# A change to a kernel

A Trainium2 kernel in raw Bass. Each change is traced through the code before it is run; then its result is given, and at the end why.

## The inputs

From the reference program:

~~~python
D_MODEL = 2048
BATCH = 1
SEQ = 256
DEPTH = 1
CHUNK = 64
N_MIXERS = 2
N_RWKV = (DEPTH + N_MIXERS - 1) // N_MIXERS
N_MAMBA = DEPTH // N_MIXERS
RWKV_HEAD = 64
RWKV_HEADS = D_MODEL // RWKV_HEAD
LORA_DECAY = 96
LORA_ICLR = 96
LORA_VALUE = 64
LORA_GATE = 256
GN_EPS = 64e-5
SSM_INNER = 2 * D_MODEL
SSM_HEAD = 64
SSM_HEADS = SSM_INNER // SSM_HEAD
SSM_GROUPS = 8
SSM_HPG = SSM_HEADS // SSM_GROUPS
SSM_STATE = 128
SSM_CONV = 4
SSM_BC = SSM_GROUPS * SSM_STATE
SSM_CONV_DIM = SSM_INNER + 2 * SSM_BC
SSM_PROJ = SSM_INNER + SSM_CONV_DIM + SSM_HEADS
FFN_HIDDEN = 5504
FFN_CONV = 3
RMS_EPS = 1e-6
N_MOD = 6
ATTN_WIDTH = D_MODEL // 2
HEAD_DIM = 64
N_Q_HEADS = ATTN_WIDTH // HEAD_DIM
N_KV_HEADS = 2
GROUP = N_Q_HEADS // N_KV_HEADS
KV_WIDTH = N_KV_HEADS * HEAD_DIM
WINDOW = 128
BLOCK = 128
RNN_WIDTH = D_MODEL - ATTN_WIDTH
RNN_HEAD_DIM = 128
N_RNN_HEADS = RNN_WIDTH // RNN_HEAD_DIM
MIX_WIDTH = ATTN_WIDTH + RNN_WIDTH
D_FF = 4 * D_MODEL
EPS = 1e-6
def setup_inputs(seed=0):
    out = dict(first_inputs(seed))
    for name, value in second_inputs(seed + 1).items():
        if name != "x":
            out[name + "_2"] = value
    return out
def setup_inputs(seed=0):
    import zlib
    import numpy as np
    out = dict(_drawn_inputs(seed))
    spreads = {}
    factors = {'rwkv_w1': 3.418,
     'rwkv_w2': 3.391,
     'rwkv_a0': 2.79,
     'rwkv_ln_b': 8.0,
     'ffn_conv_b': 8.0,
     'rnn_lb_logits_2': 8.0,
     'rnn_norm_gain_2': 2.827,
     'attn_sinks_2': 2.728,
     'attn_out_gain_2': 3.177}
    for name, (base, spread) in spreads.items():
        noise = np.random.default_rng([zlib.crc32(name.encode()), seed]).standard_normal(out[name].shape)
        drawn = base * np.exp(spread * noise) if base else spread * noise
        out[name] = jnp.asarray(drawn.astype(out[name].dtype))
    for name, factor in factors.items():
        out[name] = (out[name] * factor).astype(out[name].dtype)
    return out
~~~

## The kernel

This version passes the check below. Parts that the changes do not touch are left out, as marked.

~~~python
from contextlib import ExitStack
import numpy as np
import concourse.bass as bass
from concourse import mybir
ALU = mybir.AluOpType
ACT = mybir.ActivationFunctionType
AX = mybir.AxisListType.X
F32 = mybir.dt.float32
FR = mybir.dt.float32r
U32 = mybir.dt.uint32
P = 128
T = 256
# ... lines 13 to 15 left out
NF = FFN // P
PROJ = 5376
NP_ = PROJ // P
DFF = 8192
# ... lines 20 to 25 stand in the diff
ADA_BANK = (2, 3, 2) + (7,) * 9
ROW_BANKS = ((0, 1), (4, 7))
EARLY = 32
MASKED = 5
VEC_FIELDS = [
    ("c", 16), ("ada_b", 96), ("ada_table", 96), ("norm_mix_pre", 16), ("norm_mix_post", 16),
    ("norm_ffn_pre", 16), ("norm_ffn_post", 16), ("rwkv_mu", 96), ("rwkv_w0", 16), ("rwkv_a0", 16),
    ("rwkv_k_k", 16), ("rwkv_k_a", 16), ("rwkv_r_k", 16), ("rwkv_ln_w", 16), ("rwkv_ln_b", 16),
# ... lines 34 to 37 left out
CST_FIELDS = [("ident", 128), ("ones", 128), ("blk", 128), ("gmask", 128), ("lmask", 384), ("istack", 64),
# ... lines 39 to 51 left out
class Steps:
    def __init__(self, sem, names):
        self.sem, self.n = sem, len(names)
        self.place = {name: i + 1 for i, name in enumerate(names)}
    def __call__(self, b, name):
        return self.sem, b * self.n + self.place[name]
# ... lines 58 to 72 left out
def two_blocks(nc, A):
    ctx = ExitStack()
    with ctx:
        def sem(name):
            return ctx.enter_context(nc.semaphore("s_" + name))
# ... lines 78 to 129 left out
        for tiles in p_groups:
            runs = []
            for tile in tiles:
                if runs and tile == sum(runs[-1]):
                    runs[-1] = (runs[-1][0], runs[-1][1] + 1)
                else:
                    runs.append((tile, 1))
            segs.append(runs)
# ... lines 138 to 140 left out
        for q in range(4):
            segs = [[(i, 4)] for i in range(16 * q, 16 * q + 16, 4)]
            f1 = plan_gemm(A["w_up_2"][0], segs, list(range(ND)))
            g_m.append((f1, plan_gemm(A["w_down_2"][0], quads, list(range(16 * q, 16 * q + 16)))))
        stream = []
        for piece in range(4):
            stream += plan_ada(piece)
        stream[30:30] = flat(g_r)[1:2]
        stream[28:28] = flat(g_r)[0:1]
        rest = [x for piece in range(4, 12) for x in plan_ada(piece)]
# ... lines 151 to 160 stand in the diff
                for ci, c in enumerate(chunks):
                    stream += [c] + ([rest.pop(0)] if rest and ci > 1 else [])
        stream += flat(g_p)
        end_p = len(stream)
        stream += flat(g_o2)
        for f1, f2 in g_m:
            stream += flat(f1) + flat(f2)
        end_m = len(stream)
        place = {c["number"]: i for i, c in enumerate(stream) if c["kind"] == "w"}
# ... lines 170 to 186 left out
        s_ada, s_adamm, s_mod = sem("ada"), sem("adamm"), sem("mod")
        s_bar = sem("bar")
        s_sc, s_bt, s_ga, s_gb = sem("sc"), sem("bt"), sem("ga"), sem("gb")
        s_sq, s_sp, s_sqmm, s_rt, s_rst = sem("sq"), sem("sp"), sem("sqmm"), sem("rt"), sem("rst")
# ... lines 191 to 193 left out
        s_rs, s_xn, s_pm, s_pg, s_um = sem("rs"), sem("xn"), sem("pm"), sem("pg"), sem("um")
# ... lines 195 to 201 left out
        s_ps, s_at = sem("ps"), sem("at")
        s_out, s_pn = sem("out"), sem("pn")
        aP = Steps(sem("aP"), "z a n bt0 bt1 g0 g1 g2 g3 bb bv".split())
        aA = Steps(sem("aA"), "kk sq s1 a1 lg pp pm cu rs kp0 bkt0 bkt1 uv1".split())
# ... lines 206 to 212 stand in the diff
        tA = Steps(sem("tA"), [f"q{lv}" for lv in range(6)])
        sP = Steps(sem("sP"), "u0 t0 s0 y0 u1 t1 s1 y1 u2 t2 s2 y2 u3 t3 y3".split())
        sA = Steps(sem("sA"), "r0 r1 r2 r3 y1".split())
        sV = Steps(sem("sV"), "u0 stt0 sd0 st0 u1 stt1 sd1 st1 u2 stt2 sd2 u3".split())
        halves_of = [f"L{n}_{i}" for n in range(8) for i in range(2)]
        gP = Steps(sem("gP"), "d0 d1 L0_0 L0_1 it0 it1".split() + halves_of[2:]
                   + "o0 o1 n0 o2 n1 o3 n2 n3 b0 b1 b2 b3".split())
        gA = Steps(sem("gA"), "lb f q g cq1 ck1 it0 it1".split()
                   + [f"{x}{n}" for n in range(2, 7) for x in ("cq", "ck")] + "L5_0 L5_1 cq7 ck7".split()
                   + "L6_0 L6_1 L7_0 L7_1 sq0 sq1 sq2 sq3 rt".split())
        gV = Steps(sem("gV"), "lb0 lb2 lb3 lbr lb4 lb5 ff ky fq e1 d0 d1 q1 k1".split()
                   + [x for n in range(MASKED) for x in (f"L{n}_0", f"L{n}_1", f"e{n + 2}", f"q{n + 2}", f"k{n + 2}")]
                   + "q7 k7 og0 og1 og2 og3 rs rc fin0 fin1 fin2 fin3".split())
        hP = Steps(sem("hP"), "sc tr av".split())
        hA = Steps(sem("hA"), "ex pr pt".split())
# ... lines 228 to 233 stand in the diff
        for gm in [g_r, g_k, g_v, g_o] + [x for p in g_f for x in p] + [g_p, g_o2] + [x for p in g_m for x in p]:
            for g, chunks in enumerate(gm.groups):
                for ch in chunks:
# ... lines 237 to 242 left out
        V = sb(ctx, "V", [P, NVEC])
        C = sb(ctx, "C", [P, NCST])
        MOD = sb(ctx, "MOD", [P, 96])
        BT = sb(ctx, "BT", [P, 96])
# ... lines 247 to 249 left out
        OMKA = GB
        RST = sb(ctx, "RST", [P, T])
        MX = sb(ctx, "MX", [P, 4, T])
        XX = sb(ctx, "XX", [P, 4, T])
# ... lines 254 to 256 left out
        banks = [pair_wt[:, 0, :], pair_wt[:, 1, :], pair_q[:, 0, :], pair_q[:, 1, :]]
# ... lines 258 to 295 left out
        sets = [{n: sb(st_s, f"{n}{q}", shape) for n, shape in (
# ... lines 297 to 303 left out
        Y1s = [MX[:, 2 * q:2 * q + 2, :].rearrange("p i t -> p (i t)") for q in range(2)]
        Y2 = XX[:, 0:2, :].rearrange("p i t -> p (i t)")
# ... lines 306 to 349 left out
        def vec(name, j=0, n=None):
            at, size = VOFF[name]
            return V[:, at + j:at + j + (size - j if n is None else n)]
# ... lines 353 to 355 left out
        ident, ones, blk = cst("ident"), cst("ones"), cst("blk")
# ... lines 357 to 459 left out
        READER = {"z": (aA, "s1"), "a": (aA, "a1"), "n": (aV, "max"), "bt0": (aA, "bkt0"),
                  "bt1": (aA, "bkt1"), "g0": (aV, "gm0"), "g1": (aV, "gm1"), "g2": (aV, "gm2"), "g3": (aV, "gm3"),
                  "bb": (aV, "bo"), "bv": (aA, "uv1"), "v": (zA, "lg"),
                  "g": (zV, "out")}
        side_bank, side_before, read_by = {}, {}, []
# ... lines 465 to 474 stand in the diff
                    side_bank[key] = banks[6 + u % 2]
                    side_before[key] = read_by[u - 2] if u > 1 else None
                    steps, step = READER[name]
                    read_by.append(steps(b, step))
# ... lines 479 to 530 left out
        for (a, a_end), (f1, f2) in zip(thirds, g_f):
            for g, chunks in enumerate(f1.groups):
                i0 = a + 2 * g
                f_uses.append((i0, min(2, a_end - i0)))
        ring_of = [("a", 0, end_r, None), ("s", end_r, end_s, (s_bar, 4)), ("b", end_s, end_p, (s_bar, 8)),
                   ("d", end_p, end_m, (s_tile, g_p.tile_end))]
        def tag_of(i):
            return next(tag for tag, lo, hi, _ in ring_of if lo <= i < hi)
        def acc_of(tag, piece):
            return ACC[tag][:, 0 if tag == "b" else piece % 2, :]
        slot_of, landed, seen = [], [], [0] * RAWN
        for tag, lo, hi, _ in ring_of:
            for i in range(lo, hi):
                slot = (i - lo) % DEPTH[tag]
                slot_of.append(slot)
                seen[slot] += 16 * len(stream[i]["parts"])
                landed.append((s_raw[slot], seen[slot]))
        def sync_program(sp):
            for tag, lo, hi, free in ring_of:
                if free and tag != "b":
# ... lines 551 to 557 stand in the diff
                        sp.wait_ge(*aG(7, "zu"))
                    if tag == "b" and i == lo + 1:
                        sp.wait_ge(*tA(7, "q5"))
                    if tag == "b" and i == lo + 2:
                        sp.wait_ge(*free)
                    if i >= lo + DEPTH[tag]:
                        old = stream[i - DEPTH[tag]]
                        if old["kind"] == "ada":
                            sp.wait_ge(s_ada, ada_done(old["number"]))
                            if old["number"] < EARLY:
                                sp.wait_ge(s_adp, old["number"] + 1)
                        else:
                            sp.wait_ge(s_wl, old["number"] + 1)
                    for dst, src in stream[i]["parts"]:
                        sp.dma_start(dst(RAW[tag], slot_of[i]), src).then_inc(s_raw[slot_of[i]], 16)
            for q in range(4):
                sp.wait_ge(s_xn, 3 * ND + 4 * q + 4)
                sp.dma_start(A["out"][:, 4 * q:4 * q + 4, :], X[:, 4 * q:4 * q + 4, :]).then_inc(s_out, 16)
            sp.wait_ge(s_out, 64)
        def tensor_program(pe):
            tally = Tally()
            at = [0]
            last7 = [None]
            def take7():
                if last7[0] is not None:
                    pe.wait_ge(*last7[0])
            def early_half(i):
                item = stream[i]
                piece, kc = item["piece"], item["kc"]
                if kc == 0 and piece == 1:
                    take7()
# ... lines 589 to 591 left out
                for m in range(2):
                    mm = pe.matmul(banks[ROW_BANKS[piece % 2][m]][0:1, :], SC[:, 2 * kc + 1:2 * kc + 2],
                                   RAW["a"][:, slot_of[i], 1024 + m * 512:1536 + m * 512], start=(kc == 0), stop=False,
                                   skip_group_check=True)
                mm.then_inc(s_adp, 1)
            def early_rows(piece):
                pe.wait_ge(s_ada, ada_done(8 * piece + 7))
                for m in range(2):
                    mm = pe.matmul(banks[ROW_BANKS[piece % 2][m]][0:1, :], ones[:, 0:1],
                                   acc_of("a", piece)[:, m * 512:m * 512 + 512], start=False, stop=True,
                                   skip_group_check=True)
                mm.then_inc(s_row, 1)
            def early_column(piece):
                pe.wait_ge(s_rowc, piece + 1)
                if piece == 2:
                    pe.wait_ge(s_mod, 1)
# ... lines 608 to 610 left out
                mm.then_inc(s_adamm, 1)
                if piece == 3:
                    last7[0] = (s_mod, 4)
            def low_rank(j):
                for which, lw, outs in ((0, LW1, [(5, 0, 0, 96)]), (1, LA1, [(5, T, 0, 96)]),
# ... lines 616 to 618 left out
                    for b, z, o, m in outs:
                        mm = pe.matmul(banks[b][0:m, z:z + T], lw[:, j, o:o + m], R[:, n % 4, :],
                                       start=(j == 0 and z == 0), stop=(j == ND - 1), skip_group_check=True)
                    mm.then_inc(s_lora, 1)
            def walk_to(end):
                while at[0] < end:
                    item, tag = stream[at[0]], tag_of(at[0])
                    at[0] += 1
                    if item["kind"] == "ada" and item["number"] < EARLY:
                        early_half(at[0] - 1)
# ... lines 629 to 640 stand in the diff
                if j == 0:
                    take7()
                if j < n_pair[stage]:
                    pe.wait_ge(s_sp, pair_at_[stage] + j // 2 + 1)
                else:
                    pe.wait_ge(s_sq, sq_at[stage] + j + 1)
                pe.matmul(banks[7][:, 0:T], ones, XX[:, (xx_at[stage] + j) % 4, :], start=(j == 0),
                          stop=(j >= n - 2 if j < n_pair[stage] else j == n - 1),
                          skip_group_check=True).then_inc(s_sqmm, 1)
                if square_done(stage, j)[1] == sum_end[stage]:
                    last7[0] = (s_rt, rms_no[stage] + 1)
# ... lines 652 to 660 left out
            def gemm(gm, acts, ready, limit, stage=None, hook=None):
                for g, chunks in enumerate(gm.groups):
                    nt = n_tiles(gm, g)
                    for ci, ch in enumerate(chunks):
# ... lines 665 to 668 left out
                        def high(kk_, k, t, half):
# ... lines 670 to 673 left out
                            pe.matmul(banks[tile_bank[i]][:, z:z + T], WH[tag][:, w, o:o + P],
                                      acts(k)[:, z:z + T], start=(k == 0 and half == 0), stop=False,
                                      skip_group_check=True)
# ... lines 677 to 717 left out
            def side(r):
                b = r + 1 if r < 7 else None
                e = r - 2 if r > 1 else None
                if b is not None:
                    s, j0 = sets[b % 3], 2 * b
                    AR, BO = s["AR"], s["BO"]
# ... lines 724 to 735 left out
                if b is not None:
                    pe.wait_ge(*aA(b, "sq"))
                    pe.matmul(take("a", b, "n")[:, :], blk, kp[:, :], start=True, stop=True).then_inc(aP.sem, 1)
                yield
                if e is not None:
# ... lines 741 to 748 stand in the diff
                        mm = pe.matmul(bank[:, m:m + 1], ACC["s"][:, piece % 2, m * P:(m + 1) * P], ones[:, 0:1],
                                       start=True, stop=True)
                    mm.then_inc(s_adamm, 1)
# ... lines 752 to 780 left out
                if b is not None:
                    pe.wait_ge(*aV(b, "bo1"))
                    pe.matmul(take("a", b, "bb")[:, :], blk, BO[:, :], start=True, stop=True).then_inc(aP.sem, 1)
# ... lines 784 to 790 left out
            def stage_t(b):
                GM, QS = sets[b % 3]["GM"], QSS[b % 2]
# ... lines 793 to 795 left out
                for lv in range(6):
# ... lines 797 to 803 left out
                    if lv == 0:
                        for n, (m, u0) in enumerate(QUADRANTS):
                            eye = istack[64 - u0:128 - u0, :]
                            pe.matmul(pair_at(pair_q, m, 64 - u0), eye, eye, start=n in (0, 1, 8, 9), stop=False,
                                      skip_group_check=True)
# ... lines 809 to 827 left out
            def stage_s(b):
                s = sets[b % 3]
                AR, GM, BKT, UV, QS = s["AR"], s["GM"], s["BKT"], s["UV"], QSS[b % 2]
# ... lines 831 to 834 left out
                for c in range(4):
# ... lines 836 to 871 left out
                    for i in range(2):
                        for h in range(2):
                            k = slice(64 * h, 64 * h + 64)
                            mm = pe.matmul(yv[k, i, c, :], UV[:, 2 * i + cp, par, k],
                                           GM[:, 2 * (i * 4 + c) + h, 64:128], start=(i == 0), stop=(c == 0),
                                           skip_group_check=True)
                    if c:
                        for i in range(2):
                            mm = pe.matmul(yv[:, i, c, :], SD[:, i, :], AR[:, i * 4 + c, 64:128], start=False, stop=True,
                                           skip_group_check=True)
# ... lines 882 to 1088 left out
        def scalar_program(act):
# ... lines 1090 to 1108 left out
            def root(stage):
                act.wait_ge(s_sqmm, sum_end[stage])
                act.activation(rst(stage), banks[7][:, 0:T], ACT.Sqrt, scale=1.0 / (P * n_sq[stage]),
                               bias=cst("eps")).then_inc(s_rt, 1)
# ... lines 1113 to 1130 left out
            def residual(stage, gm, first):
# ... lines 1132 to 1134 left out
                for j in range(12, ND):
                    act.activation(R[:, j, :], R[:, j, :], ACT.Copy, scale=GB[:, j:j + 1]).then_inc(s_rs, 1)
            def raw_norm(stage, behind, dst, gain, first):
                for j in range(ND):
# ... lines 1139 to 1141 left out
                    act.activation(dst(j)[:, 0:T], X[:, j, :], ACT.Copy, scale=vec(gain, j, 1)).then_inc(s_xh, 1)
# ... lines 1143 to 1182 left out
            def prenorm(stage, dst, scale, bias, first):
                for j in range(ND):
# ... lines 1185 to 1188 left out
                    act.activation(MX[:, i, :], MX[:, i, :], ACT.Identity, scale=scale(j),
                                   bias=bias(j)).then_inc(s_pn, 1)
                    act.wait_ge(s_pn, j + 1)
                    act.activation(dst(j)[:, 0:T], MX[:, i, :], ACT.Copy).then_inc(s_xh, 1)
            def side(r):
                b = r + 1 if r < 7 else None
                e = r - 2 if r > 1 else None
                if b is not None:
                    s, j0 = sets[b % 3], 2 * b
                    BKT, UV = s["BKT"], s["UV"]
# ... lines 1199 to 1206 left out
                    for i in range(2):
                        a = act.activation(b2(sig)[:, i, :], a_bank(b, "z")[:, i * T:(i + 1) * T], ACT.Sigmoid,
                                           bias=vec("rwkv_w0", j0 + i, 1))
                    a.then_inc(aA.sem, 1)
                    act.wait_ge(*aP(b, "a"))
                    for i in range(2):
                        a = act.activation(b2(a_)[:, i, :], a_bank(b, "a")[:, i * T:(i + 1) * T], ACT.Sigmoid,
                                           bias=vec("rwkv_a0", j0 + i, 1))
                    a.then_inc(aA.sem, 1)
                yield
                if e is not None:
                    act.wait_ge(*sA(e, "y1"))
                    act.activation(Y2, Y1s[e % 2], ACT.Square).then_inc(zA.sem, 1)
                if b is not None:
                    act.wait_ge(*aV(b, "max"))
                    act.activation(kp[:, :], kp[:, :], ACT.Ln).then_inc(aA.sem, 1)
                    act.activation(pp[:, :], cum[:, :], ACT.Exp, scale=-KAPPA).then_inc(aA.sem, 1)
                    act.wait_ge(*aG(b, "pm"))
                    act.activation(pm[:, :], pm[:, :], ACT.Exp, scale=-KAPPA).then_inc(aA.sem, 1)
                    act.activation(cum[:, :], cum[:, :], ACT.Exp, scale=KAPPA).then_inc(aA.sem, 1)
                    act.wait_ge(*aA(b, "lg"))
                    act.activation(sig[:, :], kp[:, :], ACT.Exp, scale=-0.5).then_inc(aA.sem, 1)
                    act.wait_ge(*aA(b, "rs"))
                    for i in range(2):
                        a = act.activation(b2(kp)[:, i, :], b2(a_)[:, i, :], ACT.Identity,
                                           scale=vec("rwkv_k_a", j0 + i, 1), bias=OMKA[:, j0 + i:j0 + i + 1])
# ... lines 1233 to 1235 left out
                if e is not None:
                    act.wait_ge(*zP(e, "v"))
                    act.activation(Y2, e_bank(e, "v")[:, :], ACT.Ln, scale=1.0 / 64, bias=cst("eps_head")).then_inc(
                        zA.sem, 1)
                    act.wait_ge(*zA(e, "lg"))
# ... lines 1241 to 1254 stand in the diff
                        act.wait_ge(*sP(b - 3, "y3"))
                    for gg in range(2):
                        act.wait_ge(*aP(b, f"bt{gg}"))
                        act.activation(BKT[:, 4 * gg:4 * gg + 4, :], b4(a_bank(b, f"bt{gg}")),
# ... lines 1259 to 1276 left out
            def stage_s(b):
# ... lines 1278 to 1287 left out
                if b > 1:
                    act.wait_ge(*zV(b - 2, "out"))
                act.activation(Y1s[b % 2], Y_BANK[:, :], ACT.Copy).then_inc(sA.sem, 1)
                yield
            def heads():
                for n in range(66):
                    h = n // 4
                    sl = h % 2
                    if n % 4 == 0 and h < 16:
# ... lines 1297 to 1302 left out
                        act.activation(sm[:, 4:6], sm[:, 0:2], ACT.Exp,
                                       bias=vec("attn_sinks_2", h, 1)).then_inc(hA.sem, 1)
                    if n % 4 == 1:
                        if h < 16:
# ... lines 1307 to 1309 left out
                            act.activation(SS[:, sl, 128:384], SS[:, sl, 128:384], ACT.Copy,
                                           scale=sm[:, 7:8]).then_inc(hA.sem, 1)
# ... lines 1312 to 1320 left out
            def gained(j):
                act.wait_ge(s_nm, nm_at["at"] + j + 1)
                act.activation(R[:, j, :], MX[:, (mx_at["at"] + j) % 4, :], ACT.Copy,
                               scale=vec("attn_out_gain_2", j, 1)).then_inc(s_h, 1)
# ... lines 1325 to 1437 left out
            def h_tile(j):
                act.wait_ge(s_gb, 1 + j // 8)
                act.wait_ge(s_nm, nm_at["x"] + j + 1)
                act.activation(HV[:, j, 1:T + 1], MX[:, mx_no("x", j) % 4, :], ACT.Identity, scale=GA[:, j:j + 1],
                               bias=MOD[:, j:j + 1]).then_inc(s_h, 1)
# ... lines 1443 to 1499 left out
            for f1, f2 in g_f:
                for g, chunks in enumerate(f1.groups):
# ... lines 1502 to 1513 left out
                    for t in range(2 * nt):
# ... lines 1515 to 1517 left out
                        act.activation(CVR[:, u, :], UT[:, u, 2:T + 2], ACT.Identity,
                                       scale=V[:, cwo + 172 + tile:cwo + 172 + tile + 1],
                                       bias=V[:, cbo + tile:cbo + tile + 1]).then_inc(s_cv, 1)
# ... lines 1521 to 1571 left out
        def vector_program(dve):
            tally = Tally()
            at = [0]
            unread = []
            def ada_finish(now=None):
                while unread and (now is None or unread[0][1] + 3 <= now):
# ... lines 1578 to 1585 stand in the diff
                j = 2 * kc + k
                src = RAW[tag][:, slot_of[i], k * 1024:(k + 1) * 1024]
                dve.wait_ge(*landed[i])
                if j:
                    dve.wait_ge(s_ada, ada_half_no(stream[i]["number"], k) - 1)
                    dve.scalar_tensor_tensor(out=acc, in0=src, scalar=SC[:, j:j + 1], in1=acc, op0=ALU.mult,
                                             op1=ALU.add).then_inc(s_ada, 1)
                else:
                    if piece > 1:
                        dve.wait_ge(s_adamm, piece if tag == "b" else piece - 1)
                    dve.tensor_scalar(acc, src, SC[:, j:j + 1], None, ALU.mult).then_inc(s_ada, 1)
            def walk_to(end):
                while at[0] < end:
                    i = at[0]
                    item, slot, tag = stream[i], slot_of[i], tag_of(i)
# ... lines 1601 to 1642 left out
            def evac_to(dst):
                def evac(gm, g):
                    for t in range(n_tiles(gm, g)):
                        i, d = gm.base[g] + t, dst(gm, g, t)
                        dve.wait_ge(s_evh, tally.up("evh"))
                        dve.tensor_tensor(d, banks[tile_bank[i]][:, T:2 * T], d, ALU.add).then_inc(s_ev, 1)
                return evac
            def accumulate(gm, g, first, end):
                for t in range(first, end):
                    i, d = gm.base[g] + t, to_r(gm, g, t)
                    dve.wait_ge(s_tile, i + 1)
                    dve.tensor_tensor(d, banks[tile_bank[i]][:, 0:T], d, ALU.add).then_inc(s_acc, 1)
                    dve.wait_ge(s_acc, tally.up("acc"))
                    dve.tensor_tensor(d, banks[tile_bank[i]][:, T:2 * T], d, ALU.add).then_inc(s_ev, 1)
            def mixed(dst, j, which, xu):
                col = VOFF["rwkv_mu"][0] + 16 * which + j
                dve.scalar_tensor_tensor(out=dst, in0=XX[:, xu % 4, :], scalar=V[:, col:col + 1],
                                         in1=HV[:, j, 1:T + 1], op0=ALU.mult, op1=ALU.add).then_inc(s_mix, 1)
# ... lines 1661 to 1688 left out
            def first_gain(half):
                z = slice(8 * half, 8 * half + 8)
                dve.wait_ge(s_mod, 2 * half + 2)
                dve.tensor_scalar(GA[:, z], MOD[:, 16 + 8 * half:24 + 8 * half], 1.0, None, ALU.add).then_inc(s_ga, 1)
                dve.wait_ge(s_ga, half + 1)
                dve.tensor_tensor(GA[:, z], GA[:, z], vec("norm_mix_pre", 8 * half, 8), ALU.mult).then_inc(s_gb, 1)
# ... lines 1695 to 1705 left out
            def residual(stage, lo=None, first=None):
                rms(stage)
                for jj in range(8 + (2 if lo else 1)):
# ... lines 1709 to 1714 left out
                    if 0 < jj < 9:
                        dve.wait_ge(s_pm, pm_at[stage] + jj)
                        x = X[:, 2 * jj - 2:2 * jj, :]
                        dve.tensor_tensor(x, MX[:, (u - 2) % 4:(u - 2) % 4 + 2, :], x, ALU.add).then_inc(s_xn, 2)
# ... lines 1719 to 1750 left out
            def side(r):
# ... lines 1752 to 1754 left out
                if e is not None:
                    y, k0 = Y1s[e % 2], 2 * e
                if b is not None:
                    s, j0 = sets[b % 3], 2 * b
                    AR, GM, BO, DM, DC = s["AR"], s["GM"], s["BO"], s["DM"], s["DC"]
                    dve.wait_ge(*aA(b, "s1"))
                    for i in range(2):
                        d = dve.tensor_tensor_scan(b2(cum)[:, i, :], M64, b2(sig)[:, i, :], 0.0, ALU.mult, ALU.add)
# ... lines 1763 to 1774 left out
                    dve.tensor_tensor(AR[:, :, 64:128], R[:, j0:j0 + 2, :].rearrange("p i (c t) -> p (i c) t", c=4),
                                      b8(pp), ALU.mult).then_inc(aV.sem, 1)
                yield
# ... lines 1778 to 1785 stand in the diff
                yield
                if b is not None:
                    dve.wait_ge(*aA(b, "pm"))
# ... lines 1789 to 1794 left out
                        dve.wait_ge(*aP(b - 1, "g3"))
                    dve.tensor_tensor(bkv[:, :, 1:3, :], halves(sig), halves(cum), ALU.mult).then_inc(aV.sem, 1)
                    dve.wait_ge(*aG(b, "kp"))
# ... lines 1798 to 1808 stand in the diff
                    for i in range(2):
                        d = dve.scalar_tensor_tensor(out=b2(BO)[:, i, :], in0=R[:, j0 + i, :],
                                                     scalar=vec("rwkv_r_k", j0 + i, 1), in1=b2(kp)[:, i, :],
# ... lines 1812 to 1821 left out
                if e is not None:
                    dve.wait_ge(*zP(e, "g"))
                    dve.wait_ge(*zV(e, "add"))
                    dve.tensor_tensor(R[:, k0:k0 + 2, :], b2(e_bank(e, "g")), b2(y), ALU.mult).then_inc(zV.sem, 1)
# ... lines 1826 to 1830 left out
            def stage_t(b):
                wide = istack[:, None, None, :].to_broadcast([P, 2, 4, 64])
                for lv in range(6):
# ... lines 1834 to 1837 left out
                    if lv == 0:
                        dve.wait_ge(*tV(b, "w0"))
                        dve.tensor_tensor(two4(TS), two4(WS), wide, ALU.add).then_inc(tV.sem, 1)
                    yield
                    if 0 < lv < 5:
                        dve.wait_ge(*tP(b, f"t{lv}"))
                        dve.tensor_tensor(two4(TS), pair_all(pair_wt), two4(TS), ALU.add).then_inc(tV.sem, 1)
                yield
            def stage_s(b):
                s, j0 = sets[b % 3], 2 * b
                UV, BO = s["UV"], s["BO"]
                sv = U_BANK[:, 0:128].rearrange("p (i n) -> p i n", i=2)
                for c in range(4):
# ... lines 1851 to 1859 left out
                    if c < 3:
# ... lines 1861 to 1863 left out
                        if c:
                            dve.wait_ge(*sV(b, f"st{c - 1}"))
                            dve.tensor_tensor(STT[:, :, :], sv, ST[:, :, :], ALU.add).then_inc(sV.sem, 1)
# ... lines 1867 to 1871 left out
                                          STT[:, :, None, :].to_broadcast([P, 2, 2, 64]), dm,
                                          ALU.mult).then_inc(sV.sem, 1)
                        if c < 2:
# ... lines 1875 to 1886 stand in the diff
                    if h < 16:
                        sm, sl = SM[:, h, :], h % 2
                    if n % 4 == 0 and h < 16:
# ... lines 1890 to 1895 left out
                        dve.scalar_tensor_tensor(out=SS[:, sl, 0:128], in0=DIST[:, 128:256], scalar=slope,
                                                 in1=banks[6][:, 0:128], op0=ALU.mult, op1=ALU.add)
                        dve.scalar_tensor_tensor(out=SS[:, sl, 128:384], in0=DIST, scalar=slope,
                                                 in1=banks[6][:, 128:384], op0=ALU.mult,
                                                 op1=ALU.add).then_inc(hV.sem, 1)
# ... lines 1901 to 1906 left out
                    if n % 4 == 1 and h < 16:
                        dve.wait_ge(*hA(h, "ex"))
                        dve.tensor_tensor(sm[:, 6:8], sm[:, 2:4], sm[:, 4:6], ALU.add).then_inc(hV.sem, 1)
# ... lines 1910 to 1912 left out
            def lower_bounds():
# ... lines 1914 to 1920 left out
                dve.tensor_tensor(LB[:, :, 3], LB[:, :, 1], LB[:, :, 2], ALU.add).then_inc(gV.sem, 1)
# ... lines 1922 to 1926 left out
                dve.tensor_scalar(LB[:, :, 5], LB[:, :, 4], -1.0, 1.0, ALU.mult, ALU.add).then_inc(gV.sem, 1)
# ... lines 1928 to 1944 left out
            def beside_p():
                slots, bounds = heads(), lower_bounds()
                def hook(g, ci):
# ... lines 1948 to 1955 left out
                    if g == 10 and ci == 1:
                        dve.wait_ge(s_wl, g_p.end)
                        dve.wait_ge(*gV(0, "ff"))
                        dve.tensor_scalar(KY[:, :, :], FR_, -1.0, 1.0, ALU.mult, ALU.add).then_inc(gV.sem, 1)
# ... lines 1960 to 2011 left out
            def hgrn():
                def masked(n):
                    h = 2 ** n
                    mk = MK[:, 64 * n:64 * n + 64].rearrange("p (g b t) -> p g b t", g=1, t=h)
                    for i in range(2):
                        dve.wait_ge(*gP(0, f"L{n}_{i}"))
                        dve.wait_ge(*gV(0, f"L{n - 1}_{i}" if n else f"d{i}"))
                        dve.copy_predicated(am_part(i, h), mk.to_broadcast([P, 8, 64 // h, h]),
                                            l_part(f"L{n}_{i}", h)).then_inc(gV.sem, 1)
# ... lines 2021 to 2024 left out
                def gated(step):
                    o = R[:, 8 + 2 * step:10 + 2 * step, :]
                    dve.wait_ge(*gA(0, f"sq{step}"))
# ... lines 2028 to 2045 left out
                dve.tensor_scalar(HN[:, :], banks[7][:, 0:16], 1.0 / 128, 1e-6, ALU.mult, ALU.add).then_inc(gV.sem, 1)
# ... lines 2047 to 2057 left out
            dve.tensor_tensor(BT[:, :], vec("ada_b"), vec("ada_table"), ALU.add).then_inc(s_bt, 1)
# ... lines 2059 to 2072 left out
            ada_finish()
# ... lines 2074 to 2082 left out
            ada_finish()
            barrier(dve, tally)
            dve.wait_ge(s_m64, 16)
            weave(side(-1))
# ... lines 2087 to 2098 stand in the diff
                      ada_round(r) if r < 8 else first_weights() if r == 8 else None)
            barrier(dve, tally)
            lim = g_p.end
            split_all("o", xb)
# ... lines 2103 to 2108 stand in the diff
            dve.wait_ge(s_ga, 3)
            dve.tensor_tensor(GA[:, :], GA[:, :], vec("norm_ffn_pre"), ALU.mult).then_inc(s_gb, 1)
            prenorm("f", xb, g_f[0][0].first)
            n_ut, n_val, group = 0, 0, 0
            for f1, f2 in g_f:
                for g, chunks in enumerate(f1.groups):
# ... lines 2115 to 2118 left out
                    for t in range(2 * nt):
                        i, u = f1.base[g] + t, (n_ut + t) % 4
                        dve.wait_ge(s_evh, tally.up("evh"))
                        dve.tensor_tensor(UT[:, u, 2:T + 2], banks[tile_bank[i]][:, T:2 * T], UT[:, u, 2:T + 2],
                                          ALU.add).then_inc(s_ev, 1)
                    for t in range(2 * nt):
# ... lines 2125 to 2128 left out
                        dve.scalar_tensor_tensor(out=y, in0=UT[:, u, 1:T + 1],
                                                 scalar=V[:, cwo + 86 + tile:cwo + 86 + tile + 1], in1=y,
                                                 op0=ALU.mult, op1=ALU.add).then_inc(s_cv1, 1)
                        dve.wait_ge(s_cv1, n_ut + t + 1)
                        dve.scalar_tensor_tensor(out=y, in0=UT[:, u, 0:T], scalar=V[:, cwo + tile:cwo + tile + 1],
                                                 in1=y, op0=ALU.mult, op1=ALU.add).then_inc(s_cv2, 1)
# ... lines 2135 to 2146 left out
                if f2 is g_f[-1][1]:
                    ada_finish()
                    dve.wait_ge(s_mod, 12)
# ... lines 2150 to 2165 left out
            for f1, f2 in g_m:
                for g, chunks in enumerate(f1.groups):
                    for ch in chunks:
                        walk(min(ch["number"] + 2, lim - 1))
                    for t in range(4):
                        i, y = f1.base[g] + t, UM[:, (n_um + t) % 4, :]
                        dve.wait_ge(s_evh, tally.up("evh"))
                        dve.tensor_tensor(y, banks[tile_bank[i]][:, T:2 * T], y, ALU.add).then_inc(s_ev, 1)
# ... lines 2174 to 2194 left out
        def gpsimd_program(pool):
# ... lines 2196 to 2203 left out
            def pair_sums(stage):
                for j in range(0, n_pair[stage], 2):
                    u = xx_at[stage] + j
                    pool.wait_ge(s_sq, sq_at[stage] + j + 2)
                    pool.tensor_tensor(XX[:, u % 4, :], XX[:, u % 4, :], XX[:, (u + 1) % 4, :],
                                       ALU.add).then_inc(s_sp, 1)
# ... lines 2210 to 2342 left out
~~~

## The check

Each version is built for the chip and then run in the instruction-level simulator with its race detector on. The run must end, and the outputs must be finite and agree with the reference within bounds. A version can fail by a data race, a semaphore race, a deadlock, NaN or inf, wrong values, a read of memory that it has not written, or a refusal by the build. The simulator fills memory that was never written with NaN and refuses most reads of bytes that still belong to an earlier tile. The race detector takes semaphore waits and drains, with what follows from them, as order. Queue order serves between TensorE's matmuls and transposes, except in the row-tile case below; on another engine it does not order a compute instruction's write after an earlier compute instruction's read, whatever the distance. It also counts as data races, when nothing orders them, two engines on one PSUM bank and 32-partition quadrant, reads included; two matmuls from different row tiles of one tiling mode into one bank and quadrant; and two Pool instructions in which different Q7 cores both read or both write the same 16 partitions, the cores being counted from each operand's start partition. A wait on an engine's compute instruction covers its earlier compute instructions. Most reads of SBUF or PSUM bytes last written under another tensor's name are refused, padding included.

## Change 1, to the kernel above

~~~diff
--- before.py
+++ after.py
@@ -20,6 +20,7 @@
 NU = DFF // P
 KAPPA = float(np.exp(-0.5))
 RAWN = 4
+PIECE_AT = {3: 6, 6: 7, 8: 8}
 DEPTH = {"a": 4, "s": 2, "b": 4, "d": 4}
 WN = 3
 ADA_BLOCK = (0, 2, 1, 3) + tuple(range(4, 12))
@@ -151,10 +152,10 @@
         for n, c in enumerate(flat(g_r) + flat(g_k) + flat(g_v)):
             stream += [c] * (n > 1) + ([rest.pop(0)] if n % 16 in (3, 5, 7, 9, 11) or n == 45 else [])
         end_r = len(stream)
-        stream += [rest.pop(0) for _ in range(32)]
+        stream += [rest.pop(0) for _ in range(24)]
         end_s = len(stream)
         for n, c in enumerate(flat(g_o)):
-            stream += [c]
+            stream += [c] + ([rest.pop(0)] if 2 <= n < 10 else [])
         for f1, f2 in g_f:
             stream += flat(f1)
             for chunks in f2.groups:
@@ -206,7 +207,7 @@
         aV = Steps(sem("aV"), "cum max ar1 kkn ar0 bk1 bk bo1 gm0 gm1 gm2 gm3 bo".split())
         aG = Steps(sem("aG"), "pm kp ka zu0 zu".split())
         zP = Steps(sem("zP"), "v g".split())
-        zA = Steps(sem("zA"), "sq lg rs ln".split())
+        zA = Steps(sem("zA"), "sq lg rs".split())
         zV = Steps(sem("zV"), "nrm add out".split())
         tP = Steps(sem("tP"), [f"{x}{lv}" for lv in range(6) for x in "wtq" if x != "t" or 0 < lv < 5])
         tV = Steps(sem("tV"), [f"{x}{lv}" for lv in range(6) for x in "wt" if x != "t" or lv < 5])
@@ -228,6 +229,8 @@
         hV = Steps(sem("hV"), "ss mx nm dn rc".split())
         def ada_half_no(number, k):
             return number + 1 if number < EARLY else EARLY + 2 * (number - EARLY) + k + 1
+        def ada_cols(piece):
+            return T + 8 * piece if 8 < piece < 10 else 0
         def ada_done(number):
             return ada_half_no(number, 1)
         chunk_done, n_used = {}, 0
@@ -465,10 +468,10 @@
         for r in range(-1, 10):
             for kind, name in ROUND:
                 b = r + 1 if kind == "a" else r - 2
-                if kind == "p" and r in (2, 4, 6, 8):
+                if kind == "p" and r in PIECE_AT:
                     side_bank[kind, r, name] = banks[6 + len(read_by) % 2]
                     side_before[kind, r, name] = read_by[len(read_by) - 2]
-                    read_by.append((s_mod, 6 + r // 2))
+                    read_by.append((s_mod, PIECE_AT[r] + 1))
                 elif kind != "p" and 0 <= b < 8:
                     u = len(read_by)
                     key = (kind, b, name)
@@ -551,7 +554,7 @@
                     sp.wait_ge(*free)
                 for i in range(lo, hi):
                     if tag == "b" and i == lo:
-                        sp.wait_ge(s_ada, ada_done(8 * 9 + 7))
+                        sp.wait_ge(s_ada, ada_done(8 * 8 + 7))
                         sp.wait_ge(*aP(7, "bv"))
                         sp.wait_ge(*aA(7, "uv1"))
                         sp.wait_ge(*aV(7, "bo"))
@@ -629,12 +632,15 @@
                     elif item["kind"] == "ada" and item["kc"] == 7:
                         piece = item["piece"]
                         pe.wait_ge(s_ada, ada_done(item["number"]))
-                        take7()
+                        z = ada_cols(piece)
+                        if not z:
+                            take7()
                         for m in range(8):
-                            mm = pe.matmul(banks[7][:, m:m + 1], acc_of(tag, piece)[:, m * P:(m + 1) * P],
-                                           ones[:, 0:1], start=True, stop=True)
+                            mm = pe.matmul(banks[7][:, z + m:z + m + 1], acc_of(tag, piece)[:, m * P:(m + 1) * P],
+                                           ones[:, 0:1], start=not z, stop=True, skip_group_check=True)
                         mm.then_inc(s_adamm, 1)
-                        last7[0] = (s_mod, piece + 1)
+                        if not z:
+                            last7[0] = (s_mod, piece + 1)
             def walk(number):
                 walk_to(place[number] + 1)
             def stat(stage, j, n):
@@ -741,8 +747,8 @@
                     pe.wait_ge(*zA(e, "sq"))
                     pe.matmul(take("e", e, "v")[:, :], blk, Y2, start=True, stop=True).then_inc(zP.sem, 1)
                 yield
-                if r in (2, 4, 6, 8):
-                    piece = 5 + r // 2
+                if r in PIECE_AT:
+                    piece = PIECE_AT[r]
                     bank = take("p", r, "w")
                     pe.wait_ge(s_ada, ada_done(8 * piece + 7))
                     for m in range(8):
@@ -1241,14 +1247,6 @@
                     act.activation(Y2, Y2, ACT.Exp, scale=-0.5).then_inc(zA.sem, 1)
                 yield
                 yield
-                if e is not None:
-                    y, k0 = Y1s[e % 2], 2 * e
-                    act.wait_ge(*zV(e, "nrm"))
-                    for i in range(2):
-                        yi = y[:, i * T:(i + 1) * T]
-                        a = act.activation(yi, yi, ACT.Identity, scale=vec("rwkv_ln_w", k0 + i, 1),
-                                           bias=vec("rwkv_ln_b", k0 + i, 1))
-                    a.then_inc(zA.sem, 1)
                 yield
                 if b is not None:
                     if b > 2:
@@ -1578,8 +1576,8 @@
                     piece = unread.pop(0)[0]
                     dve.wait_ge(s_adamm, piece + 1)
                     o = 8 * ADA_BLOCK[piece]
-                    dve.tensor_tensor(MOD[:, o:o + 8], banks[ADA_BANK[piece]][:, 0:8], BT[:, o:o + 8],
-                                      ALU.add).then_inc(s_mod, 1)
+                    dve.tensor_tensor(MOD[:, o:o + 8], banks[ADA_BANK[piece]][:, ada_cols(piece):ada_cols(piece) + 8],
+                                      BT[:, o:o + 8], ALU.add).then_inc(s_mod, 1)
             def ada_half(i, k):
                 tag, piece, kc = tag_of(i), stream[i]["piece"], stream[i]["kc"]
                 acc = acc_of(tag, piece)
@@ -1778,8 +1776,8 @@
                 if b is not None:
                     dve.wait_ge(*aA(b, "rs"))
                     dve.tensor_tensor(kk[:, :], kk[:, :], sig[:, :], ALU.mult).then_inc(aV.sem, 1)
-                if r in (2, 4, 6, 8):
-                    piece = 5 + r // 2
+                if r in PIECE_AT:
+                    piece = PIECE_AT[r]
                     dve.wait_ge(s_adamm, piece + 1)
                     dve.tensor_tensor(MOD[:, 8 * piece:8 * piece + 8], side_bank["p", r, "w"][:, 0:8],
                                       BT[:, 8 * piece:8 * piece + 8], ALU.add).then_inc(s_mod, 1)
@@ -1798,11 +1796,19 @@
                     dve.tensor_tensor(bkv[:, :, 0:4:3, :], halves(kp), halves(cum), ALU.mult).then_inc(aV.sem, 1)
                 if e is not None:
                     dve.wait_ge(*zA(e, "rs"))
-                    dve.tensor_tensor(y, y, Y2, ALU.mult).then_inc(zV.sem, 1)
+                    for i in range(2):
+                        z = slice(i * T, i * T + T)
+                        d = dve.scalar_tensor_tensor(out=y[:, z], in0=y[:, z], scalar=vec("rwkv_ln_w", k0 + i, 1),
+                                                     in1=Y2[:, z], op0=ALU.mult, op1=ALU.mult)
+                    d.then_inc(zV.sem, 1)
                 yield
                 if e is not None:
-                    dve.wait_ge(*zA(e, "ln"))
-                    dve.tensor_tensor(y, y, sets[e % 3]["BO"][:, :], ALU.add).then_inc(zV.sem, 1)
+                    dve.wait_ge(*zV(e, "nrm"))
+                    for i in range(2):
+                        z = slice(i * T, i * T + T)
+                        d = dve.scalar_tensor_tensor(out=y[:, z], in0=y[:, z], scalar=vec("rwkv_ln_b", k0 + i, 1),
+                                                     in1=sets[e % 3]["BO"][:, z], op0=ALU.add, op1=ALU.add)
+                    d.then_inc(zV.sem, 1)
                 if b is not None:
                     if e is not None:
                         dve.wait_ge(*zV(e, "add"))
@@ -1875,12 +1881,11 @@
                             dve.tensor_tensor(ST[:, :, :], STT[:, :, :], dec, ALU.mult).then_inc(sV.sem, 1)
             def ada_round(r):
                 yield
-                for m in range(4):
+                for m in range(3):
                     for k in range(2):
-                        ada_half(end_r + 4 * r + m, k)
+                        ada_half(end_r + 3 * r + m, k)
                         yield
-                        if m + k < 4:
-                            yield
+                        yield
             def heads():
                 for n in range(66):
                     h = n // 4
@@ -2087,12 +2092,12 @@
             def first_weights():
                 for _ in range(8):
                     yield
+                for _ in range(3):
+                    yield
                 at[0] = end_s
-                dve.wait_ge(s_ada, ada_done(8 * 9 + 7))
-                dve.wait_ge(s_adamm, 10)
+                dve.wait_ge(s_ada, ada_done(8 * 8 + 7))
+                dve.wait_ge(s_adamm, 9)
                 walk(g_o.first)
-                for _ in range(3):
-                    yield
                 walk(g_o.first + 1)
             for r in range(10):
                 weave(stage_t(r) if r < 8 else None, stage_s(r - 1) if 0 < r < 9 else None, side(r),
@@ -2103,6 +2108,7 @@
             dve.wait_ge(s_mod, 6)
             gates(vec("norm_mix_post"), MOD[:, 32:48])
             gemm(g_o, lim, evac_to(to_r))
+            ada_finish()
             residual("o")
             dve.wait_ge(s_mod, 10)
             dve.tensor_scalar(GA[:, :], MOD[:, 64:80], 1.0, None, ALU.add).then_inc(s_ga, 1)
~~~

### Trace

**Step 1. The hunks.**
- `PIECE_AT = {3: 6, 6: 7, 8: 8}` replaces rounds (2, 4, 6, 8) with pieces 6..9.
- Stream: ring "s" takes 24 ada items instead of 32; 8 items are interleaved behind `g_o` chunks 2..9, in ring "b".
- `zA` loses step "ln".
- `ada_cols(piece)`: 328 for piece 9, else 0.
- Side-bank table: "p" entries at r in 3, 6, 8, read mark `(s_mod, PIECE_AT[r] + 1)`.
- SP: the first ring "b" DMA waits `ada_done(71)`.
- PE `walk_to`: piece 9 skips `take7()`, writes `banks[7][:, 328:336]` with `start=False`, leaves `last7` alone.
- PE `side`: piece from `PIECE_AT`.
- ACT `side`: the Identity block on `y` is removed.
- DVE `ada_finish`: reads bank 7 at `ada_cols`.
- DVE `side`: `PIECE_AT`; "nrm" and "add" become two `scalar_tensor_tensor` each.
- `ada_round`: 3 items per round.
- `first_weights`: `ada_done(71)`, `s_adamm` 9, three yields moved.
- `ada_finish()` added after `gemm(g_o, ...)`.

**Step 2. Item counts.** `rest` holds pieces 4..11, 8 items each, 64 in all. Before, ring "s" ended at item 79 with 32 items, so it began at 48. Now it holds 48..71, pieces 6, 7, 8. `g_o` takes 72..79, piece 9. The FFN still takes 80..95. `ada_round(r)` for r = 0..7 handles `end_r + 3r + m`: r = 0 gives 48..50, r = 4 gives 60..62, r = 7 gives 69..71. The 24 match the ring.

**Step 3. Are the side rounds late enough?** Piece 6 ends at offset 7 (round 2) and is summed at r = 3. Piece 7 ends at offset 15 (round 5), summed at r = 6. Piece 8 ends at offset 23 (round 7), summed at r = 8. Each PE wait `ada_done(8 * piece + 7)` refers to an earlier round, so no cycle forms there. Piece 8 starts at offset 16 (round 5) in `ACC["s"][:, 0]`, and waits `s_adamm >= 7`, posted at r = 3. Piece 7 starts in round 2 and waits `s_adamm >= 6`, a piece of ring "a". `s_mod` marks are 7, 8, 9, equal to piece + 1.

**Step 4. Ring "b" entry.** `ada_done(71)` = 32 + 2·39 + 2 = 112, the last DVE read of ring "s". `s_adamm >= 9` is piece 8's sum. Both constants follow the shorter ring. Piece 9 starts `acc_of("b", 9)` with `j == 0`, a `tensor_scalar` write after `s_adamm >= 9`. Piece 10 waits `s_adamm >= 10`, the PE read of piece 9's accumulator, which closes that reuse. Whether `ACC["b"]` aliases a buffer live during `g_o` is decided in lines left out.

**Step 5. The moved layer norm.** Old: `(y·Y2)·w + b`, then `+ BO`. New: `(y·w)·Y2`, then `(y + b) + BO`; the same value. All operands lie in SBUF from partition 0, fp32, one pointer scalar each. The removed ACT block carried one wait, `zV(e, "nrm")`, and the increment "ln". DVE now holds `dve.wait_ge(*zV(e, "nrm"))` itself; "nrm" rides on the second half and covers the first. ACT's next write of `Y2`, the Square of e + 1, must follow DVE's read of `Y2` in "nrm" of e. For b set, `act.wait_ge(*aP(b, "bt0"))` and later DVE steps may carry that order through left-out lines. For r = 7 and 8, b is None; ACT's `sA(e, "y1")` follows `act.wait_ge(*zV(b - 2, "out"))`, which covers only e − 2 for the Y1 copy of e. The order for Square(e+1) after "nrm"(e) then depends on `stage_s` waits in lines left out. The risk is noted, not settled.

**Step 6. Is `start=False` on columns 328..335 an overwrite or an add?** The Trainium skill, page "PSUM — Partial Sum Buffer", states that a `first_mm` matmul clears the bits of the whole bank on the quadrants written, and that a matmul without it overwrites where the bit is clear. `stat` opens its sum with `start=(j == 0)` on `banks[7][:, 0:T]`, 128 partitions, clearing the bank and setting only columns 0..255. If stat's j = 0 of stage "o" precedes piece 9, columns 328..335 are clear and are overwritten. If it did not, side-bank writes `[:, :]` with `start=True` would have left all 512 columns set, and piece 9 would add onto stale data. The design, no `take7()` and columns above T, fits an open stat group. When `stat` first runs inside `gemm` is in lines left out.

**Step 7. Who touches bank 7 around piece 9?** PE: stat matmuls of stage "o" into 0..255, piece 9 into 328..335. ACT: `root`, after `act.wait_ge(s_sqmm, sum_end[stage])`, reads `banks[7][:, 0:T]`. DVE: `ada_finish` reads `banks[7][:, 328:336]`, since `ADA_BANK[9]` = 7, after `dve.wait_ge(s_adamm, 10)` only. All span 128 partitions. The same page states that two engines on one bank and quadrant collide even at disjoint columns, reads included, and the check counts that as a race.

**Step 8. When does DVE read piece 9?** Item 79 follows `g_o` chunk 9. `ada_finish(now)` fires when `unread[0][1] + 3 <= now`; if DVE's walk calls it, the read falls near chunk 12, inside `g_o`. Otherwise it falls at the new `ada_finish()` after `gemm(g_o, ...)`. The calling lines are left out, so both cases are run.

**Step 9. Case A, read inside `g_o`.** The read increments `s_mod` to 10. Inside `g_o`, PE waits on `s_mod` for bank 7 only through `take7()`, run at `j == 0` with `last7[0]`, and piece 9 no longer sets `last7`. Later stat matmuls wait on `s_sq` or `s_sp`. They are ordered after the read through `s_ev` of later evacuations. A stat matmul for a tile evacuated before the read, and issued after piece 9's matmuls, is ordered neither way. Stat lags its tiles by the square and pair-sum steps, so such a matmul is likely.

**Step 10. Case B, read after `gemm`.** DVE has done its last evacuation (`s_ev`) and waits only `s_adamm >= 10`, posted long before. The last tiles are squared after that evacuation, summed into bank 7 by `stat`, then read by `root`. None of these waits on `s_mod` 10: `s_sq`, `s_sp`, `s_sqmm` derive from `s_ev`, which precedes the read. DVE has no wait on `s_sqmm` or `s_rt` before the read; `rms(stage)` comes in `residual("o")`, afterwards. The read is unordered against the final stat writes and against ACT's `root` read, unless the squares are DVE's own later work, which the printed lines do not show.

**Step 11. Weighing.** Counts and semaphore values agree, so no deadlock is expected. In either case of step 8 the DVE read of `banks[7][:, 328:336]` has no printed line ordering it against PE's stat writes or ACT's `root` on the same bank. That bank conflict ranks first; the `Y2` order of step 5 ranks second and is also a race; stale accumulation (step 6) would show only later as wrong values. The forecast is a data race on PSUM bank 7.

Verdict before the run: it fails with a data race (chance of passing: 30 in 100).

### Result

The version failed with a data race.

~~~text
PsumBankConflict: PSUM bank conflict (core 0): PE WRITE(ps7) and the earlier DVE READ(ps7) both use PSUM bank 7, partitions 0-31, and nothing orders them: the earlier instruction is DVE instruction #798 and engine PE is only synchronized with DVE instructions through #797.
Prior Instruction I-6946 : DVE TensorTensor wait:S[s_adamm]>=10 out=[dt.float32@MOD_set+72:[[96, 128], [1, 8]]] in=[dt.float32@ps7_set+328:[[512, 128], [1, 8]], dt.float32@BT_set+72:[[96, 128], [1, 8]]] op=AluOpType.add  update:S[s_mod]++1
Current Instruction I-17551 :  PE Matmult wait:S[s_sp]>=4 out=[dt.float32@ps7_set:[[512, 128], [1, 256]]] in=[dt.float32@XX_set+512:[[1024, 128], [1, 256]], dt.float32@C_set+128:[[978, 128], [1, 128]]] start_tensor_calc=False stop_tensor_calc=False tile_size=(128, 128) tile_position=(0, 0)  update:S[s_sqmm]++1
~~~

## Trying a fix

Steps 7 to 10 found this fault. DVE #798 adds piece 9 from `ps7_set+328` into `MOD_set+72`; the later PE write is a `stat` matmul into columns 0..255, waiting `s_sp` >= 4 and ordered only through #797. Since `last7` ignores piece 9, the read must follow stage "o"'s sums and `root`.

~~~diff
--- before.py
+++ after.py
@@ -1573,5 +1573,5 @@
             unread = []
             def ada_finish(now=None):
-                while unread and (now is None or unread[0][1] + 3 <= now):
+                while unread and (now is None or unread[0][1] + 3 <= now and not ada_cols(unread[0][0])):
                     piece = unread.pop(0)[0]
                     dve.wait_ge(s_adamm, piece + 1)
@@ -1704,4 +1704,7 @@
             def residual(stage, lo=None, first=None):
                 rms(stage)
+                if stage == "o":
+                    dve.wait_ge(s_rt, rms_no[stage] + 1)
+                    ada_finish()
                 for jj in range(8 + (2 if lo else 1)):
                     u = mx_at[stage] + 2 * jj
@@ -2109,5 +2112,4 @@
             gates(vec("norm_mix_post"), MOD[:, 32:48])
             gemm(g_o, lim, evac_to(to_r))
-            ada_finish()
             residual("o")
             dve.wait_ge(s_mod, 10)
~~~

The `s_rt` wait puts the read after all of stage "o"'s sums and after ACT's read. The next stage's squares need `s_xn`, which DVE posts later, so PE's next write follows too. The guard keeps a walk from reading piece 9 early. Left to chance are a second user of bank 7 in left-out lines, the scope of `rms_no`, and stale written-bits at columns 328..335 if `stat` opened after piece 9. The order looks sound, so passing is likelier than not. Chance of passing: 80 in 100.

The patched version passed the check.

The run confirms that the patched version passes; it was not run on a chip. The patch cures the fault; its guard rules out a read of piece 9 inside the walk. That the next stage's squares wait on `s_xn` also rests on left-out lines. "The read must follow" is too strong: a PE wait on the read's `s_mod` mark before the first `stat` matmul after piece 9's would also do, if DVE can reach the read without anything that PE issues behind that wait. The guard was not tested alone, and whether the walk read piece 9 early rests on left-out lines.

## Why change 1 failed

The Trainium skill, "PSUM — Partial Sum Buffer", gives the rule: two engines on one bank and quadrant need an order, even at disjoint columns. Before the change piece 9 was summed in `side`, with its read listed in `read_by`, and pieces summed in `walk_to` always set `last7`. In change 1 piece 9 has neither. By that page, overlapping accesses raise `PSUM_COLLISION` (status 1004) on a chip and the reader mostly gets wrong data.

The trace in hindsight. Steps 7 and 9 decided it, and their points on the read's one wait and on the missing `last7` mark hold. So do the counts (328, 112, items 48..71 and 72..79).

Steps 8 to 10 rested on left-out callers of `ada_finish`, and "near chunk 12" was a guess. The patch closes both case A and case B. Steps 4 (`ACC["b"]` aliasing), 5 (`Y2` order) and 6 (stale accumulation) also rested on left-out lines; the patched version keeps that code, and the simulator found none of them.

To carry over. When a result is placed in spare columns of a PSUM bank that holds an open accumulation, check that the other engine's read is ordered against the group's remaining matmuls, and against a third engine's read of the sum. A wait taken only at the group's first matmul does not cover them.
